# A change to a kernel

A Trainium2 kernel in raw Bass. Each change is traced through the code before it is run; then its result is given, and at the end why.

## The inputs

From the reference program:

~~~python
D_MODEL = 1024
BATCH = 1
SEQ = 256
DEPTH = 1
M_HEADS = 4
M_HEAD_DIM = 128
M_WIDTH = M_HEADS * M_HEAD_DIM
M_CONV = 4
M_CHUNK = 64
A_HEADS = 8
A_HEAD_DIM = 64
A_WIDTH = A_HEADS * A_HEAD_DIM
MOBA_BLOCK = 256
MOBA_TOPK = 3
Q_BLOCK = 64
ROPE_THETA = 10000.0
D_FF = ((8 * D_MODEL + 3 * 256 - 1) // (3 * 256)) * 256
N_MOD = 6
IN_SPLITS = (M_WIDTH, M_WIDTH, M_WIDTH, M_WIDTH, M_HEADS, M_HEADS, A_WIDTH, A_WIDTH, A_WIDTH, D_MODEL, D_MODEL)
D_IN = 4 * M_WIDTH + 2 * M_HEADS + 3 * A_WIDTH + 2 * D_MODEL
F_GATE_OFFSET = 4 * M_WIDTH + M_HEADS
RMS_EPS = 1e-6
POOL_WINDOWS = (2, 4, 8, 16)
N_POOL_GROUPS = len(POOL_WINDOWS)
POOL_GROUP_DIM = D_MODEL // 8
POOL_WIDTH = N_POOL_GROUPS * POOL_GROUP_DIM
SSD_WIDTH = D_MODEL
SSD_HEAD_DIM = 64
SSD_HEADS = SSD_WIDTH // SSD_HEAD_DIM
SSD_GROUPS = 2
HEADS_PER_GROUP = SSD_HEADS // SSD_GROUPS
SSD_STATE = 128
SSD_CONV = 4
SSD_CHUNK = 128
CONV_DIM = SSD_WIDTH + 2 * SSD_GROUPS * SSD_STATE
PEER_HEADS = 8
D_KEY = 256
def setup_inputs(seed=0):
    out = dict(first_inputs(seed))
    for name, value in second_inputs(seed + 1).items():
        if name != "x":
            out[name + "_2"] = value
    return out
def setup_inputs(seed=0):
    import zlib
    import numpy as np
    out = dict(_drawn_inputs(seed))
    spreads = {}
    factors = {'ada_b': 2.704,
     'norm1_g': 8.0,
     'norm2_g': 7.099,
     'conv_b': 64.0,
     'm_norm_g': 8.0,
     'norm_mix_2': 6.003,
     'norm_ffn_2': 22.064,
     'pool_b_2': 8.0,
     'pool_scale_2': 3.61,
     'conv_b_2': 21.836,
     'd_skip_2': 200.0,
     'ssd_norm_2': 36.118,
     'norm_final_2': 25.711}
    for name, (base, spread) in spreads.items():
        noise = np.random.default_rng([zlib.crc32(name.encode()), seed]).standard_normal(out[name].shape)
        drawn = base * np.exp(spread * noise) if base else spread * noise
        out[name] = jnp.asarray(drawn.astype(out[name].dtype))
    for name, factor in factors.items():
        out[name] = (out[name] * factor).astype(out[name].dtype)
    return out
~~~

## The kernel

This version passes the check below. Parts that the changes do not touch are left out, as marked.

~~~python
from contextlib import ExitStack, contextmanager
import concourse.bass as bass
from concourse import mybir
F32 = mybir.dt.float32
F32R = mybir.dt.float32r
F16 = mybir.dt.float16
I32 = mybir.dt.int32
U32 = mybir.dt.uint32
ALU = mybir.AluOpType
ACT = mybir.ActivationFunctionType
AX = mybir.AxisListType
P = 128
T = 256
NT = T // P
D = 1024
KC = D // P
MH, MD = 4, 128
# ... lines 18 to 51 left out
SLOTS = 4
HALF = 512
RING_A = (("tok_v", 4), ("gates", 1), ("mixers", 40), ("ssq2", 1), ("gate", 22),
          ("ssq_both", 1), ("win2_pool", 4), ("win2_z", 8), ("ssd_decay", 16), ("x_scale", 1), ("ssq_ssd", 1), ("ssq_ffn", 1), ("query", 16),
          ("experts", 128))
RING_D = (("ssq1", 1), ("tok_qk", 4), ("qk", 8), ("attn_scores", 8), ("m_decay", 4), ("gate_cols", 1), ("m_scores", 4),
          ("m_out", 4), ("ymT", 4), ("proj", 16), ("wout", 8), ("up", 22), ("down", 4), ("dt", 1), ("xbc", 12), ("dt_cols", 1),
          ("xs_tok", 4), ("pool", 4), ("cb", 2), ("ssd", 8), ("wout2", 4), ("scores", 16), ("picksT", 4))
BANKS = 4
# ... lines 61 to 70 left out
    at, n = {}, 0
    for name, count in stages:
        at[name] = n
        n += count
    return at
A_AT, D_AT = starts(RING_A), starts(RING_D)
# ... lines 77 to 92 left out
    before = {c: c.n for c in per}
# ... lines 94 to 102 left out
        self.eng, self.sem, self.count = eng, sem, Count()
# ... lines 104 to 107 left out
class Fill:
    def __init__(self, pe, psum, ready, drained):
        self.pe, self.psum, self.ready, self.drained, self.count = pe, psum, ready, drained, Count()
    def bank(self):
        n = self.count.n
        self.count.n += 1
        assert n >= BANKS or self.count.loop is None
        if n >= BANKS:
            self.pe.wait_ge(self.drained, self.count.value(BANKS))
        return self.psum[:, n % BANKS, :]
    def full(self, ins):
        ins.then_inc(self.ready, 1)
class Empty:
    def __init__(self, eng, psum, ready, drained):
        self.eng, self.psum, self.ready, self.drained, self.count = eng, psum, ready, drained, Count()
    def bank(self):
        n = self.count.n
        self.count.n += 1
        self.eng.wait_ge(self.ready, self.count.value())
        return self.psum[:, n % BANKS, :]
    def free(self, ins, settle=False):
# ... lines 129 to 131 left out
def two_mixers_program(nc, x, c, c_2, pos, cols_in, bias_tok, pool_w, keys, ada, ada2, gates, tok, feat, proj,
                       wout, gateup, down, dt, win2, wout2, query, expert_down, expert_up, out):
    with ExitStack() as ctx:
        def sb(name, shape, dt=F32):
            return ctx.enter_context(nc.sbuf_tensor(name, shape, dt))
        sems = {}
        def sem(name):
            if name not in sems:
                sems[name] = ctx.enter_context(nc.semaphore(name))
            return sems[name]
        psA = ctx.enter_context(nc.psum_tensor("psA", [P, BANKS, 512], F32))
# ... lines 143 to 146 left out
        def at_place(name, at, n, dt=F32):
            return nc.alloc_sbuf_tensor_at(name, [P, n], dt, offset=map_at + 4 * at)
        RAW, HI, LO, X_AT, M_AT, H_AT, ARENA = 0, 4096, 6144, 8192, 10240, 12288, 16384
        raw = at_place("raw", RAW, SLOTS * 1024)
        w_hi = at_place("w_hi", HI, SLOTS * HALF, F32R)
        w_lo = at_place("w_lo", LO, SLOTS * HALF, F32R)
        xT = at_place("xT", X_AT, KC * T)[:, :].rearrange("p (k t) -> p k t", t=T)
# ... lines 154 to 158 left out
        ident = sb("ident", [P, P])
        ones = sb("ones", [P, P])
# ... lines 161 to 163 left out
        mods = sb("mods", [P, 2, 48])
        scale_cols = sb("scale_cols", [P, 2, KC])
        eps = sb("eps", [P, 1])
# ... lines 167 to 236 left out
        after = ADA_SLOTS * D + 2 * D
        keysT = part(arena, after, 16, NK)
        z2T = part(arena, after + 2048, 24, T)
        at = after + 2048 + 24 * T
# ... lines 241 to 250 left out
        xn2 = part(arena, at, KC, T)
# ... lines 252 to 276 left out
        r_i, r_f, r_abs, r_e, r_u, r_t, r_l, r_s = [row(i) for i in range(8)]
        rows_1 = psA[:, (A_AT["ssq_both"] + 1) % BANKS, :]
        rows_2 = psA[:, (A_AT["ssq_both"] + 2) % BANKS, :]
# ... lines 280 to 282 left out
        mx = part(small, 16, 16)
        nmx = part(small, 32, 16)
        sums = part(small, 48, 16)
        rsums = part(small, 64, 16)
        m_stat = part(small, 80, 5, NT * MH)
# ... lines 288 to 293 stand in the diff
        one_root = part(small, 233, 1)
# ... lines 295 to 302 stand in the diff
        iota_k = rms[:, P:2 * P]
        top_v = part(late, 0, NT * QH, TOPK)
        pick_a = part(late, 256, NT * QH, TOPK)
        pick_b = part(late, 512, NT * QH, TOPK)
        idx = part(late, 768, NT * QH, 2, TOPK)
# ... lines 308 to 320 left out
        GROUPS = 2
# ... lines 322 to 332 left out
        raw_full = [sem(f"raw_full{s}") for s in range(SLOTS)]
        ada_full = [sem(f"ada_full{s}") for s in range(2 * KC)]
        raw_first_full = [sem(f"raw_first_full{s}") for s in range(SLOTS)]
        hi_ready, lo_ready, half_used, ada_used = sem("hi_ready"), sem("lo_ready"), sem("half_used"), sem("ada_used")
        a_ready, a_drained = sem("a_ready"), sem("a_drained")
        d_ready, d_drained = sem("d_ready"), sem("d_drained")
        block = ctx.enter_context(nc.Block())
        @block.sync
        def _(sp):
# ... lines 342 to 345 left out
            for z in range(2):
                sp.dma_start(xT[:, 4 * z:4 * z + 4, :], x[:, 4 * z:4 * z + 4, :]).then_inc(sem(f"x_in{z}"), 16)
            units, adas = Count(), Count()
            def load(src, width=1024):
                n = units.n
                units.n += 1
                if n >= 2 * SLOTS:
                    v = 2 * (n - (SLOTS if n >= 3 * SLOTS else 2 * SLOTS)) + 2
                    sp.wait_ge(lo_ready, v if units.loop is None else units.loop * 2 + v)
                own_place = SLOTS <= n < 2 * SLOTS
                dst = (raw_first if own_place else raw)[:, n % SLOTS * 1024:(n % SLOTS + 1) * 1024]
                if width < 1024:
                    dst = dst.rearrange("p (a n) -> p a n", n=width)
# ... lines 359 to 365 left out
            def stream(src, n, beside=None):
                turns, rest = divmod(n, 4)
# ... lines 368 to 439 left out
        def _(pool):
# ... lines 441 to 451 left out
            halves = Count()
# ... lines 453 to 461 left out
            def sum_heads():
# ... lines 463 to 465 left out
                nc.gpsimd.tensor_tensor(xn2[:, 0, :], xn2[:, 0, :], xn2[:, 1, :], ALU.add).then_inc(sem("y_sums"), 1)
            for first, n in ((0, DVE_FIRST), (DVE_LAST, MIX_FIRST + 2 - DVE_LAST),
# ... lines 468 to 471 left out
                elif first:
                    pool.wait_ge(lo_ready, halves.n)
# ... lines 474 to 482 left out
            for j in range(2):
                nc.gpsimd.tensor_tensor(mT[:, j, :], U[:, KC + j, :], rinv[:, :], ALU.mult).then_inc(sem("y_first_pair"), 1)
        @block.scalar
        def _(act):
            A = Empty(act, psA, a_ready, a_drained)
# ... lines 488 to 495 left out
            nc.scalar.copy(bias_hi[rows, :], bias_rows[rows, 0:512]).then_inc(sem("bias_hi"), 1)
            halves = Count()
            def next_stage():
                next_stage.n += 1
            next_stage.n = 0
            def split_half():
                n = halves.n
                halves.n += 1
                if n >= SLOTS:
                    act.wait_ge(half_used, halves.value(SLOTS) + next_stage.n)
                if 8 <= n < 16 and n % 2 == 0:
                    act.wait_ge(raw_first_full[n // 2 % SLOTS], 16)
                elif n % 2 == 0:
                    at = 16 * (n // 8 + (1 if n < 8 else 0))
                    act.wait_ge(raw_full[n // 2 % SLOTS], at if halves.loop is None else halves.loop * 2 + at)
                nc.scalar.copy(w_hi[:, n % SLOTS * HALF:(n % SLOTS + 1) * HALF], raw_half(n)).then_inc(hi_ready, 1)
            def split(n_units=1):
                for _ in range(2 * n_units):
                    split_half()
            def table_of_roots():
                nc.scalar.activation(one_root, eps[:, 0:1], ACT.Sqrt)
            def square(src, sq, j, n, ready, signal):
                act.wait_ge(*ready)
                nc.scalar.activation(sq[:, j:j + n, :], src[:, j:j + n, :], ACT.Square,
                                     scale=D ** -0.5).then_inc(sem(signal), 1)
# ... lines 521 to 531 stand in the diff
                    nc.scalar.activation(roots[:, 1, :], sums[:, 1, :], ACT.Sqrt,
# ... lines 533 to 542 stand in the diff
                    nc.scalar.activation(h_hi[:, j, :], sq[:, j, :], ACT.Identity, bias=shifts[:, j:j + 1],
                                         scale=1.0).then_inc(sem("h_hi"), 1)
                    if j == split_behind:
                        split_half()
            norm_modulated.n = 0
            act.wait_ge(sem("eps_set"), 1)
            for k in range(KC // 2):
                act.wait_ge(sem(f"x_in{k // 2}"), 16)
                nc.scalar.activation(xn[:, 2 * k:2 * k + 2, :], xT[:, 2 * k:2 * k + 2, :], ACT.Square,
# ... lines 552 to 557 left out
            act.wait_ge(d_ready, D_AT["ssq1"] + 1)
            nc.scalar.activation(rms[:, :], psD[:, D_AT["ssq1"] % BANKS, 0:T], ACT.Sqrt,
                                 bias=eps[:, 0:1]).then_inc(d_drained, 1)
            def first_h(j):
                act.wait_ge(ada_used, 2 * j + 2)
                nc.scalar.activation(scale_cols[:, 0, j:j + 1], mods[:, 0, KC + j:KC + j + 1], ACT.Identity,
                                     bias=scale_b[:, j:j + 1], scale=col("norm1", j))
                own(nc.scalar.activation(mods[:, 0, j:j + 1], mods[:, 0, j:j + 1], ACT.Identity,
                                         bias=col("ada_b", j), scale=1.0))
# ... lines 567 to 569 left out
                nc.scalar.copy(h_hi[:, j, :], xn[:, j, :]).then_inc(sem("h_hi"), 1)
# ... lines 571 to 584 left out
            def log1p_exp(k, between=None):
# ... lines 586 to 592 left out
                nc.scalar.activation(r_l[0:n, :], r_u[0:n, :], ACT.Ln).then_inc(sem("row_ln"), 1)
# ... lines 594 to 600 left out
            def qk_bias(j):
# ... lines 602 to 605 left out
                nc.scalar.activation(b[:, T:2 * T], b[:, 0:T], ACT.Identity,
                                     bias=col("b_feat", j)).then_inc(sem("qk_biased"), 1)
# ... lines 608 to 612 left out
            def m_silu(first):
                for j in range(first, first + 4):
                    act.wait_ge(d_drained, D_AT["qk"] + j + 1)
                    nc.scalar.activation(convT[:, j, :], convT[:, j, :], ACT.Silu,
                                         bias=col("conv_b", j)).then_inc(sem("m_qk"), 1)
# ... lines 618 to 653 left out
            for u in range(8, Z_N):
                split_half()
                A.free(nc.scalar.activation(zT[:, u, :], A.bank()[:, 0:T], ACT.Identity,
                                            bias=col("b_feat", u)))
# ... lines 658 to 674 left out
            def upper_m(j):
                act.wait_ge(d_drained, D_AT["proj"] + 2 * j + 2)
                nc.scalar.copy(h_hi[:, j, :], mT[:, j, :]).then_inc(sem("m_hi"), 1)
# ... lines 678 to 684 left out
            for j in range(KC):
                if j < KC - 1:
                    split(1)
                square(xT[:, :, :], xn, j, 1, (d_drained, D_AT["wout"] + j + 1), "x_squared")
            split(1)
            norm_modulated("ssq2", xn, mods[:, 0, 3 * KC:4 * KC])
            def f_upper(j):
                act.wait_ge(d_drained, j + (D_AT["up"] + 1))
                nc.scalar.copy(f_hi[:, j, :], fT[:, j, :]).then_inc(sem("f_hi"), 1)
# ... lines 694 to 700 left out
            with repeat(act, 5, {A.count: 4, halves: 16}) as i:
# ... lines 702 to 704 left out
            f_upper(FC - 1)
            for at, n, src in ((0, T, mask_st[:, :]), (T, P, mask_st[:, 0:P])):
                nc.scalar.copy(mask_r[:, at:at + n], src).then_inc(sem("decay_consts"), 1)
            nc.scalar.copy(ident_r, ident[:, :]).then_inc(sem("decay_consts"), 1)
            for at in (0, P, 2 * P):
                nc.scalar.copy(u_rows[:, at:at + P], mask_st[:, P:T]).then_inc(sem("decay_consts"), 1)
# ... lines 711 to 722 stand in the diff
            log1p_exp(1, split_half)
            def xbc_silu(j):
                act.wait_ge(d_drained, D_AT["xbc"] + j + 1)
                nc.scalar.activation(xbcT[:, j, :], xbcT[:, j, :], ACT.Silu,
                                     bias=col("conv_b2", j)).then_inc(sem("xbc"), 1)
            split_half()
            split(6)
# ... lines 730 to 732 left out
            for at, n in ((0, 0), (T, P)):
                nc.scalar.copy(u_rows[0:SH, at:at + T - n], r_u[0:SH, n:T]).then_inc(sem("u_upper"), 1)
# ... lines 735 to 738 left out
            def upper_mix(j):
                nc.scalar.copy(mix_hi[:, j, :], mixT[:, j, :]).then_inc(sem("mix_hi"), 1)
# ... lines 741 to 745 left out
            for j in range(KC):
                split(1)
                A.free(nc.scalar.activation(z2T[:, Z2_Z + j, :], A.bank()[:, 0:T], ACT.Silu))
                if j >= KC - NPOOL + 1:
                    act.wait_ge(d_drained, D_AT["pool"] + j - (KC - NPOOL))
                    upper_mix(j - (KC - NPOOL + 1))
            act.wait_ge(d_drained, D_AT["dt_cols"] + 1)
            for h in range(SH):
                if h >= 4:
                    act.wait_ge(d_ready, D_AT["ssd"] + (h - 4) // 2 + 1)
                b = A.bank()
                nc.scalar.activation(ssd_w[:, h % 4, 0:T], b[:, 0:T], ACT.Exp, bias=s_cols[:, 0, 0, h:h + 1])
                A.free(nc.scalar.activation(ssd_w[:, h % 4, T:3 * P], b[:, T:3 * P], ACT.Exp,
                                            bias=s_cols[:, 0, 1, h:h + 1]))
                if h == 3:
                    act.wait_ge(d_drained, D_AT["pool"] + NPOOL)
                    upper_mix(NPOOL - 1)
            next_stage()
            table_of_roots()
            squares(mixT[:, NPOOL:MIXC, :], xn2, lambda k: (d_drained, D_AT["ssd"] + 2 * k + 2), "y_squares")
            split(1)
            A.count.n += 1
            nc.scalar.activation(rms[:, :], A.bank()[:, 0:T], ACT.Sqrt, bias=eps[:, 0:1]).then_inc(sem("y_roots"), 1)
            split(1)
            for j in range(NPOOL, MIXC):
                act.wait_ge(sem("ssd_normed"), j - NPOOL + 1)
# ... lines 772 to 781 stand in the diff
                b = A.bank()
                if j >= 4:
                    act.wait_ge(d_ready, D_AT["scores"] + j - 4 + 1)
                A.free(nc.scalar.copy(xn2[:, j % 4, :], b[:, 0:T]))
            act.wait_ge(d_drained, D_AT["scores"] + 2 * QH)
            next_stage()
            def activate(dst):
                split(1)
                A.free(nc.scalar.activation(dst, A.bank()[:, 0:T], ACT.Gelu))
            with repeat(act, EARLY // 4, {A.count: 4, halves: 8}) as i:
# ... lines 792 to 811 left out
            for j in range(EARLY + 8, P - LATE):
# ... lines 813 to 815 left out
                if P - LATE - 6 <= j < P - LATE - 2:
                    if j == P - LATE - 6:
                        act.wait_ge(sem("picked"), 1)
                    for _ in range(2):
                        e = P - LATE + EARLY + 2 * ones_n.n
                        ones_n.n += 1
                        nc.scalar.copy(arena[:, e * T:(e + 2) * T],
                                       ones[:, :].unsqueeze(1).broadcast_to([P, 4, P])).then_inc(sem("last_ones"), 1)
# ... lines 824 to 832 left out
            def u_upper(j, slot):
                nc.scalar.copy(u_hi[:, slot, :], U[:, j, :]).then_inc(sem("u_hi"), 1)
# ... lines 835 to 864 left out
            for h in range(2):
                act.wait_ge(sem("y_banks"), 2 * h + 1)
                nc.scalar.copy(y_tok[:, 0, h * HALF:(h + 1) * HALF], psA[:, 2 * h, :]).then_inc(sem("y_first"), 1)
# ... lines 868 to 875 left out
            nc.scalar.activation(roots[:, 0, :], psA[:, 0, 0:2 * NT].rearrange("p (t c) -> p c t", c=2)[:, 0, :],
                                 ACT.Sqrt, bias=eps[:, 0:1]).then_inc(sem("final_roots"), 1)
            act.wait_ge(sem("final_rows"), 2)
            nc.scalar.copy(rinv[:, :], psA[:, 2, 0:T]).then_inc(sem("final_copied"), 1)
        @block.vector
        def _(dve):
            Dr = Empty(dve, psD, d_ready, d_drained)
# ... lines 883 to 885 left out
            V.memset(eps[:, :], EPS).then_inc(sem("eps_set"), 1)
# ... lines 887 to 890 left out
            def ada_block(which, j, c=None):
# ... lines 892 to 897 left out
                V.scalar_tensor_tensor(out=block, in0=block, scalar=1.0,
                                       in1=c_row[:, which, :] if c is None else c, op0=ALU.mult, op1=ALU.mult,
                                       accum_out=mods[:, which, bass.ds(j, 1)]).then_inc(ada_used, 1)
            lows = Count()
            def lower_half():
# ... lines 903 to 905 left out
                w = slice(n % SLOTS * HALF, (n % SLOTS + 1) * HALF)
                V.tensor_tensor(w_lo[:, w], raw[:, n % 8 * HALF:(n % 8 + 1) * HALF], w_hi[:, w].bitcast(F32),
                                ALU.subtract).then_inc(lo_ready, 1)
            def lower_weights(n_units=1):
                for _ in range(2 * n_units):
                    lower_half()
            def ada_bias(which, lo, hi, bias, blocks):
                dve.wait_ge(ada_used, blocks)
                own(V.tensor_tensor(mods[:, which, lo * KC:hi * KC], mods[:, which, lo * KC:hi * KC],
                                    col(bias, lo * KC, (hi - lo) * KC), ALU.add))
# ... lines 916 to 936 stand in the diff
                                           in1=inverse, op0=ALU.mult, op1=ALU.mult).then_inc(sem(signal), 1)
            def norm_modulated(name, xn_, gain, shift):
                inverse = inverse_root(name)
                for j in range(KC + 1):
                    if j < KC:
                        V.scalar_tensor_tensor(out=xn_[:, j, :], in0=xT[:, j, :], scalar=gain[:, j:j + 1],
                                               in1=inverse, op0=ALU.mult,
                                               op1=ALU.mult).then_inc(sem("xn_ready"), 1)
                    if j >= 1:
                        norm_modulated.n += 1
                        dve.wait_ge(sem("h_hi"), norm_modulated.n)
# ... lines 948 to 954 stand in the diff
                V.tensor_tensor(dst, src, upper.bitcast(F32), ALU.subtract).then_inc(sem(signal), 1)
            dve.wait_ge(sem("pos_in"), 16)
            own(V.tensor_copy(posf, pos_i[:, :]))
            for t in range(NT):
                own(V.tensor_scalar(trig[:, 2, t, :], col("inv_freq", 0, 32), posf[:, t:t + 1], None, ALU.mult))
# ... lines 960 to 976 left out
            V.tensor_copy(block_r[rows, :], ident[rows, 0:TOK_BLOCKS]).then_inc(sem("bias_lo"), 1)
# ... lines 978 to 986 left out
            def inverted(j):
                V.tensor_tensor(xn[:, j, :], xT[:, j, :], rinv[:, :], ALU.mult).then_inc(sem("x_inverted"), 1)
# ... lines 989 to 992 left out
            for j in range(KC):
# ... lines 994 to 997 left out
                if j == 0:
                    dve.wait_ge(d_drained, D_AT["ssq1"] + 1)
# ... lines 1000 to 1007 left out
            for b in range(2):
                for t in range(NT):
                    bank = Dr.bank()
                    turned = bank.rearrange("p (g d) -> p g d", d=32)
                    dst = toks[:, t, b * 512:(b + 1) * 512]
# ... lines 1013 to 1046 left out
            def conv_pair(j, dst, weights, at, biased=None):
                w = COLS[weights][0]
                banks = []
# ... lines 1050 to 1054 left out
                for back in range(CONV):
                    for k in range(2):
                        tap = cols[:, w + (j + k) * CONV + CONV - 1 - back:w + (j + k) * CONV + CONV - back]
                        if back == 0:
                            ins = V.tensor_scalar(dst[:, j + k, :], banks[k], tap, None, ALU.mult)
                        else:
                            dve.wait_ge(own.sem, own.count.value(1 if back < CONV - 1 else 1 - k))
                            ins = V.scalar_tensor_tensor(out=dst[:, j + k, back:T], in0=banks[k][:, 0:T - back],
# ... lines 1063 to 1117 left out
            for h in range(MH):
                b = Dr.bank()[:, 0:2 * (MD + 1)].rearrange("p (t d) -> p t d", t=NT)
                own(V.tensor_copy(nd[:, 2 * h:2 * h + 2, :], b))
                for t in range(NT):
                    ins = V.tensor_tensor_reduce(xn[:, 0, t * MD:(t + 1) * MD], b[:, t, 0:MD], nd[:, 2 * h + t, 0:MD],
# ... lines 1123 to 1146 left out
            for j in range(MH):
                dve.wait_ge(a_drained, MIXER_BANKS["attn", j] + 1)
# ... lines 1149 to 1154 left out
            dve.wait_ge(d_drained, D_AT["ymT"] + MH)
# ... lines 1156 to 1172 left out
            lower_m(KC - 2)
            lower_m(KC - 1)
            ada_bias(0, 2, 3, "ada_b", 24)
            def residual(j, bank, gate_col):
                return V.scalar_tensor_tensor(out=xT[:, j, :], in0=bank, scalar=gate_col[:, j:j + 1],
                                              in1=xT[:, j, :], op0=ALU.mult, op1=ALU.add)
# ... lines 1179 to 1185 stand in the diff
                V.tensor_tensor(xn[:, 0, :], xn[:, 0, :], xn[:, j, :], ALU.add).then_inc(sem("x_added"), 1)
                dve.wait_ge(sem("x_added"), j)
            for j in range(KC):
                if j == 6:
                    ada_bias(0, 3, 5, "ada_b", 40)
                    gains(0, 1, 4, "norm2")
                Dr.free(residual(j, Dr.bank()[:, 0:T], mods[:, 0, 2 * KC:3 * KC]), settle=True)
# ... lines 1193 to 1196 left out
                if j == KC - 2:
                    lows.n = 2 * DVE_FIRST
                    dve.wait_ge(lo_ready, lows.n)
# ... lines 1200 to 1205 left out
            V.tensor_scalar(both[:, 1, :], both[:, 1, :], EPS, None, ALU.add).then_inc(sem("both_w"), 1)
# ... lines 1207 to 1209 left out
            def up_chunk(j, behind=True):
                b = Dr.bank()
                dve.wait_ge(a_drained, j + (A_AT["gate"] + 1))
# ... lines 1213 to 1225 left out
            V.tensor_tensor(picks_r, ident[:, 0:SH], ident[:, LOW_ROWS:LOW_ROWS + SH],
# ... lines 1227 to 1230 left out
                lower_weights()
            ada_bias(0, 5, 6, "ada_b", 78)
            ada_bias(1, 0, 5, "ada_b2", 88)
            gains(1, 0, 1, "norm_mix")
            own(V.tensor_tensor(scale_cols[:, 0, :], scale_cols[:, 0, :], col("normf", 0, KC), ALU.mult))
            gains(1, 1, 4, "norm_ffn")
# ... lines 1237 to 1243 stand in the diff
                    settle=True)
            def pool_consts():
                own(V.memset(inv_t[:, 0, :], 1.0))
                own(V.tensor_tensor_scan(inv_t[:, 1, :], inv_t[:, 0, :], inv_t[:, 0, :], 0.0, ALU.add, ALU.max))
                own(V.memset(pool_a[:, :, 0:16], 0.0))
                own(V.memset(pool_b[:, :, 0:16], 0.0))
                own(V.reciprocal(inv_t[:, 0, :], inv_t[:, 1, :]))
# ... lines 1251 to 1278 left out
            def pool_sums(g):
                if g == 0:
                    dve.wait_ge(a_drained, A_AT["win2_pool"] + NPOOL)
# ... lines 1282 to 1324 left out
            inverse = inverse_root("ssq_ssd")
# ... lines 1326 to 1402 left out
            def one_hots(t):
# ... lines 1404 to 1407 left out
                first, second = hot[:, n % GROUPS, 0, :, :], hot[:, n % GROUPS, 1, :, :]
# ... lines 1409 to 1473 left out
            for h in range(2):
                dve.wait_ge(sem("y_banks"), 2 * h + 2)
                V.tensor_copy(y_tok[:, 1, h * HALF:(h + 1) * HALF], psA[:, 2 * h + 1, :]).then_inc(sem("y_second"), 1)
                for k in range(2 * h, 2 * h + 2):
                    dve.wait_ge(sem("y_turned"), k + 1)
                    for z in range(2):
                        residual(2 * k + z, psD[:, k, z * T:(z + 1) * T],
                                 mods[:, 1, 5 * KC:6 * KC]).then_inc(sem("x_final"), 1)
            dve.wait_ge(sem("final_roots"), 1)
            V.reciprocal(inverses[:, 0, :], roots[:, 0, :]).then_inc(sem("final_inverse"), 1)
            dve.wait_ge(sem("final_rows"), 1)
            dve.wait_ge(sem("x_final"), KC)
            for j in range(2, KC):
                V.scalar_tensor_tensor(out=mT[:, j, :], in0=xT[:, j, :], scalar=col("norm_final", j),
                                       in1=psA[:, 1, 0:T], op0=ALU.mult, op1=ALU.mult).then_inc(sem("y_ready"), 1)
        @block.tensor
        def _(pe):
            A = Fill(pe, psA, a_ready, a_drained)
            Dr = Fill(pe, psD, d_ready, d_drained)
            mm = nc.tensor.matmul
            halves = Count()
            norms = Count()
            def half():
                n = halves.n
                halves.n += 1
                pe.wait_ge(lo_ready, halves.value())
                s = slice(n % SLOTS * HALF, (n % SLOTS + 1) * HALF)
                return w_hi[:, s], w_lo[:, s]
            def begun(ins):
                if halves.n > 1:
                    ins.then_inc(half_used, 1)
            def stage_ends():
                pe.drain().then_inc(half_used, 1)
            def product(o, w, m, start, stop, opens=False):
                first = mm(o, w[0], m[0], start=start, stop=False, skip_group_check=True)
                if opens:
# ... lines 1510 to 1540 stand in the diff
                        pe.wait_ge(*ready(first + k))
                    done = product(b[:, 0:T], [part_[:, k * P:(k + 1) * P] for part_ in w],
                                   [part_[:, first + k, :] for part_ in rhs],
                                   start=first + k == 0, stop=last and k == 3, opens=k == 0)
                return done
            def unit(R, rhs, ready=None, beside=None):
                b = R.bank()
                for h in range(2):
                    done = half_blocks(b, half(), rhs, 4 * h, h == 1, ready)
                    if h == 1:
                        R.full(done)
                    if beside:
                        beside(h)
            def keep_clock(bank, n):
                for _ in range(n):
                    mm(bank[:, T:T + P], ones[:, :], ident[:, :], start=True, stop=True)
            def two_units(R0, R1, banks, rhs, ready):
                n = halves.n
                halves.n += 4
                def product_of(u, j):
                    h = n + 2 * u + j // 4
                    s = h % SLOTS * HALF + j % 4 * P
                    if j % 4 == 0:
                        pe.wait_ge(lo_ready, h + 1)
# ... lines 1565 to 1568 left out
                    second = mm(o, w[0], m[1], start=False, stop=False, skip_group_check=True)
                    third = mm(o, w[1], m[0], start=False, stop=j == KC - 1, skip_group_check=True)
                    return first, second, third
                for j in range(KC):
                    pe.wait_ge(*ready(j))
                    first, _, third = product_of(0, j)
                    if j % 4 == 0:
                        first.then_inc(half_used, 1)
                    if j == KC - 1:
                        R0.full(third)
                    first, second, third = product_of(1, j)
                    if j == KC - 1:
                        first.then_inc(half_used, 1)
                        second.then_inc(half_used, 1)
                        R1.full(third)
            def columns(R, n, rhs, second=None, ends=True, ready=None):
                per = 4 if second is None else 8
                turns, rest = divmod(n, per)
# ... lines 1587 to 1601 left out
            def row_unit(banks, rhs, first, last, R, between=None):
                for h in range(2):
                    w = half()
                    for k in range(4):
                        n = 4 * h + k
                        if first and n % 2 == 0:
                            banks.append(R.bank())
                        done = product(banks[n // 2][:, (n % 2) * T:(n % 2 + 1) * T],
                                       [part_[:, k * P:(k + 1) * P] for part_ in w], rhs,
                                       start=first and n % 2 == 0, stop=last, opens=k == 0)
                        if last and n % 2 == 1:
# ... lines 1613 to 1618 stand in the diff
                    pe.wait_ge(*ready(k))
# ... lines 1620 to 1632 stand in the diff
            def tok_bank(R, block):
                b = R.bank()
                rows = slice(0, TOK_BLOCKS)
                for part_ in (bias_hi, bias_lo):
                    mm(b, block_r[rows, block:block + 1].broadcast_to([TOK_BLOCKS, P]), part_[rows, :],
                       start=part_ is bias_hi, stop=False, skip_group_check=True)
                return b
            pe.wait_ge(sem("c_one"), 1)
            for k in range(2):
                mm(c_banks[:, k * 512:(k + 1) * 512], ones[0:1, :], c_one[:, k * 512:(k + 1) * 512],
# ... lines 1643 to 1645 left out
            banks = [[tok_bank(A, 2) for _ in range(NT)]]
            pe.wait_ge(sem("x_sums"), 1)
            Dr.full(mm(ssq_bank[:, 0:T], ones[:, :], xn[:, 0, :], start=True, stop=True))
            banks = [[tok_bank(Dr, 0) for _ in range(NT)], [tok_bank(Dr, 1) for _ in range(NT)]] + banks
# ... lines 1650 to 1675 left out
            def turn_qk(j):
                pe.wait_ge(d_drained, D_AT["tok_qk"] + 2 * NT)
# ... lines 1678 to 1683 left out
            def attn_scores(h):
                pe.wait_ge(a_drained, MIXER_BANKS["qkT", 2 * (h // 2) + 1] + 1)
# ... lines 1686 to 1706 left out
            def attn_out(pr):
                b = A.bank()
                for z in range(2):
                    h = 2 * pr + z
                    pe.wait_ge(a_drained, MIXER_BANKS["probsT", h] + 1)
# ... lines 1712 to 1717 left out
            def m_out(h):
                pe.wait_ge(d_drained, D_AT["m_scores"] + h + 1)
                pe.wait_ge(a_drained, A_AT["tok_v"] + 2 * NT)
# ... lines 1721 to 1747 left out
            with repeat(pe, 2, {halves: 8, Dr.count: 8}):
                for _ in range(8):
                    b = Dr.bank()
                    y = [part_[:, _ % 2 * 4:_ % 2 * 4 + 4, :] for part_ in (y_hi, y_lo)]
                    ready = (lambda k: (sem("y_lo"), 4 + k + 1)) if _ == 0 else None
                    Dr.full(half_blocks(b, half(), y, 0, True, ready))
            stage_ends()
            columns(Dr, 8, h_parts, ready=lambda k: (sem("m_lo"), k + 1))
            b = A.bank()
            first_banks = [A.bank(), Dr.bank()]
            keep_clock(first_banks[1], 2)
            pe.wait_ge(sem("x_added"), KC - 2)
            mm(b[:, 0:T], ones[:, :], xn[:, 0, :], start=True, stop=False)
            pe.wait_ge(sem("x_squared"), KC)
            A.full(mm(b[:, 0:T], ones[:, :], xn[:, KC - 1, :], start=False, stop=True))
            keep_clock(first_banks[0], 18)
            two_units(A, Dr, first_banks, h_parts, lambda k: (sem("h_lo"), KC + k + 1))
            columns(A, 42, h_parts, Dr)
# ... lines 1766 to 1773 stand in the diff
                pe.wait_ge(sem("dt_rows"), 1)
                b = Dr.bank()
                for k, src in ((0, r_u), (1, r_i)):
                    for t in range(NT):
                        at = (k * NT + t) * SH
                        last = nc.tensor.transpose(b[:, at:at + SH], src[0:SH, t * P:(t + 1) * P],
                                                   ident[0:SH, 0:SH])
                Dr.full(last)
            def turn_xs(j):
                t, side = divmod(j, 2)
# ... lines 1784 to 1801 left out
            behind = {0: (dt_cols,), 1: (turn_xs, 0), 2: (turn_xs, 1), 3: (turn_xs, 2), 4: (turn_xs, 3),
# ... lines 1803 to 1815 left out
            def ssd_pair(j):
                pe.wait_ge(sem("ssd_w"), j + 1)
                b = Dr.bank()
                for z in range(2):
# ... lines 1820 to 1822 left out
                    mm(o[:, 0:T], xs_tok[:, 0, h * SP:(h + 1) * SP], w[:, 0:T], start=True, stop=False,
                       skip_group_check=True)
                    last = mm(o[:, P:T], xs_tok[:, 1, h * SP:(h + 1) * SP], w[:, T:3 * P], start=False, stop=True,
                              skip_group_check=True)
                Dr.full(last)
# ... lines 1828 to 1832 left out
                cb(g)
            for h in range(2, 4):
                ssd_decay(h)
            for j in range(KC):
                if j < KC - 2:
# ... lines 1838 to 1851 stand in the diff
                b = Dr.bank()
                for t in range(NT):
# ... lines 1854 to 1861 stand in the diff
                    unit(A, h_parts)
                if j == 2 * QH - 1:
                    stage_ends()
                if j >= 1:
                    key_scores(j - 1)
# ... lines 1867 to 1869 left out
            for src in [picked[:, z, :] for z in range(3)] + [low_over_high]:
                b = Dr.bank()
                for t in range(NT):
                    last = nc.tensor.transpose(b[:, t * P:(t + 1) * P], src[:, t * P:(t + 1) * P], ident[:, :])
# ... lines 1874 to 1902 left out
            def expert(j, n, first=False):
                pe.wait_ge(sem("u_lo"), n)
                u = (u_hi[:, j % 4, :], u_lo[:, j % 4, :])
                for h in range(2):
                    w = half()
                    for t in range(NT):
                        if first:
                            late_unit = P - BANKS + (2 * h + t - A_AT["experts"] - P) % BANKS
                            pe.wait_ge(a_drained, A_AT["experts"] + late_unit + 1)
# ... lines 1912 to 1959 left out
def kernel(**inputs):
# ... lines 1961 to 1972 left out
        for src, to in at:
# ... lines 1974 to 1984 left out
    down = a["expert_down_2"][0].reshape(P, P, KC, P)
    down = np.ascontiguousarray(down.transpose(1, 3, 2, 0)).reshape(P, P, D)
# ... lines 1987 to 2002 left out
    for name, (at, width) in COLS.items():
# ... lines 2004 to 2036 left out
~~~

## The check

Each version is built for the chip and then run in the instruction-level simulator with its race detector on. The run must end, and the outputs must be finite and agree with the reference within bounds. A version can fail by a data race, a semaphore race, a deadlock, NaN or inf, wrong values, a read of memory that it has not written, or a refusal by the build. The simulator fills memory that was never written with NaN and refuses most reads of bytes that still belong to an earlier tile.

## Change 1, to the kernel above

~~~diff
--- before.py
+++ after.py
@@ -288,6 +288,7 @@
         s_cols = part(small, 128, 2, NT, SH)
         a_col = part(small, 192, 2)
         both_w = part(small, 208, KC, 2)
+        sum_rows = r_l[0:2, :]
         roots = part(small, 224, 2, NT)
         inverses = part(small, 228, 2, NT)
         eps_both = part(small, 232, 1)
@@ -295,8 +296,6 @@
         posf = part(small, 200, 2)
         rinv = sb("rinv", [P, T])
         rms = sb("rms", [P, T])
-        inv_diag = rms[:, :].rearrange("p (t n) -> p t n", t=NT)
-        x_diag = rinv[:, :].rearrange("p (t n) -> p t n", t=NT)
         pos_i = sb("pos_i", [P, NT], I32)
         scores = part(arena, 28672, NT, 2 * QH, NK)
         eq = part(arena, 28672, TOPK, NT * QH, TOPK)
@@ -521,11 +520,23 @@
             def squares(src, sq, ready, signal="sq_ready"):
                 for k in range(KC // 2):
                     square(src, sq, 2 * k, 2, ready(k), signal)
+            def residual_squares(last_bank, n):
+                for k in range(KC // 2 - 1):
+                    square(xT[:, :, :], xn2, 2 * k, 2, (d_drained, last_bank - 2 + k), "sq_ready")
+                square(xT[:, :, :], xn2, KC - 2, 1, (sem("x_seventh"), n), "sq_ready")
+                square(xT[:, :, :], xn2, KC - 1, 1, (d_drained, last_bank + 1), "sq_ready")
+            def copy_sums(name, n):
+                act.wait_ge(sem("row_sums"), n)
+                nc.scalar.copy(sum_rows, psA[0:2, A_AT[name] % BANKS, 0:T]).then_inc(sem("sums_copied"), 1)
             def roots_of(name):
-                if name == "ssq_both":
+                if name in ("ssq_both", "ssq_ffn"):
                     A.count.n += 1
                     act.wait_ge(a_ready, A_AT[name] + 1)
                     b = psA[:, A_AT[name] % BANKS, :]
+                if name == "ssq_ffn":
+                    nc.scalar.activation(roots[:, 0, :], b[:, 0:2 * NT].rearrange("p (t c) -> p c t", c=2)[:, 0, :],
+                                         ACT.Sqrt, bias=eps[:, 0:1]).then_inc(sem("roots"), 1)
+                elif name == "ssq_both":
                     sums = b[:, 0:2 * NT].rearrange("p (t c) -> p c t", c=2)
                     nc.scalar.activation(roots[:, 0, :], sums[:, 0, :], ACT.Sqrt,
                                          bias=eps[:, 0:1]).then_inc(sem("x_roots"), 1)
@@ -533,10 +544,10 @@
                                          bias=eps_both).then_inc(sem("roots"), 1)
                 else:
                     A.free(nc.scalar.activation(rms[:, :], A.bank()[:, 0:T], ACT.Sqrt, bias=eps[:, 0:1]))
-            def norm_modulated(name, sq, shifts, ready=None, split_behind=None):
-                if ready:
-                    squares(xT[:, :, :], sq, ready)
+            def norm_modulated(name, sq, shifts, behind=None, split_behind=None):
                 roots_of(name)
+                if behind:
+                    behind()
                 for j in range(KC):
                     norm_modulated.n += 1
                     act.wait_ge(sem("xn_ready"), norm_modulated.n)
@@ -711,12 +722,12 @@
             next_stage()
             with repeat(act, 5, {halves: 8}):
                 split(4)
-            split(1)
+            split_half()
             table_of_roots()
-            squares(xT[:, :, :], xn2, lambda k: (d_drained, D_AT["down"] + k + 1))
-            split(1)
-            next_stage()
-            norm_modulated("ssq_both", xn2, mods[:, 1, 0:KC], split_behind=6)
+            residual_squares(D_AT["down"] + 3, 1)
+            copy_sums("ssq_both", 1)
+            split_half()
+            norm_modulated("ssq_both", xn2, mods[:, 1, 0:KC], lambda: (split(1), next_stage()), split_behind=6)
             split_half()
             split(1)
             nc.scalar.activation(a_col[0:SH, 0:1], col("a_log", parts=SH), ACT.Exp).then_inc(sem("a_exp"), 1)
@@ -772,10 +783,12 @@
                 upper_mix(j)
                 if j in (5, 7, 9):
                     split(1)
-            split(6)
-            squares(xT[:, :, :], xn2, lambda k: (d_drained, D_AT["wout2"] + k + 1))
-            split(1)
-            norm_modulated("ssq_ffn", xn2, mods[:, 1, 3 * KC:4 * KC])
+            split(5)
+            split_half()
+            residual_squares(D_AT["wout2"] + 3, 2)
+            copy_sums("ssq_ffn", 2)
+            split_half()
+            norm_modulated("ssq_ffn", xn2, mods[:, 1, 3 * KC:4 * KC], lambda: split(1))
             next_stage()
             for j in range(2 * QH):
                 split(1)
@@ -916,21 +929,17 @@
             def gains(which, k, vec, name):
                 own(V.scalar_tensor_tensor(out=scale_cols[:, k, :], in0=mods[:, which, vec * KC:(vec + 1) * KC],
                                            scalar=1.0, in1=col(name, 0, KC), op0=ALU.add, op1=ALU.mult))
-            def diagonal(dst, root_cols, inverse_cols, signal):
-                own(V.reciprocal(inverse_cols, root_cols))
-                for t in range(NT):
-                    V.tensor_scalar(dst[:, t, :], ident[:, :], inverse_cols[:, t:t + 1], None,
-                                    ALU.mult).then_inc(sem(signal), 1)
             def inverse_root(name):
-                if name != "ssq_both":
-                    inverse = rinv[:, :] if name != "ssq_ssd" else psA[:, A_AT[name] % BANKS, T:2 * T]
-                    dve.wait_ge(*((sem("y_roots"), 1) if name == "ssq_ssd" else (a_drained, A_AT[name] + 1)))
-                    own(V.reciprocal(inverse, rms[:, :]))
-                    return inverse
-                dve.wait_ge(sem("roots"), 1)
-                diagonal(inv_diag, roots[:, 1, :], inverses[:, 1, :], "inv_diag")
-                dve.wait_ge(sem("inv_rows"), 1)
-                return psA[:, A_AT[name] % BANKS, T:2 * T]
+                if name in ("ssq_both", "ssq_ffn"):
+                    c, n = (1, 1) if name == "ssq_both" else (0, 2)
+                    dve.wait_ge(sem("roots"), n)
+                    V.reciprocal(inverses[:, c, :], roots[:, c, :]).then_inc(sem("inverted"), 1)
+                    dve.wait_ge(sem("inv_rows"), n)
+                    return psA[:, A_AT[name] % BANKS, T:2 * T]
+                inverse = rinv[:, :] if name != "ssq_ssd" else psA[:, A_AT[name] % BANKS, T:2 * T]
+                dve.wait_ge(*((sem("y_roots"), 1) if name == "ssq_ssd" else (a_drained, A_AT[name] + 1)))
+                own(V.reciprocal(inverse, rms[:, :]))
+                return inverse
             def scaled(dst, src, gain, inverse, signal):
                 for j in range(KC):
                     V.scalar_tensor_tensor(out=dst[:, j, :], in0=src[:, j, :], scalar=gain[:, j:j + 1],
@@ -948,7 +957,8 @@
                         V.scalar_tensor_tensor(out=h_lo[:, j - 1, :], in0=xn_[:, j - 1, :],
                                                scalar=shift[:, j - 1:j], in1=h_hi[:, j - 1, :].bitcast(F32),
                                                op0=ALU.add, op1=ALU.subtract).then_inc(sem("h_lo"), 1)
-                if name == "ssq_both":
+                if name in ("ssq_both", "ssq_ffn"):
+                    dve.wait_ge(sem("xn_ready"), norm_modulated.n)
                     dve.sem_inc(a_drained, 1)
             norm_modulated.n = 0
             def lower(dst, src, upper, signal):
@@ -1179,7 +1189,9 @@
             def residual_all(gate_col):
                 for k in range(BANKS):
                     b = Dr.bank()
-                    residual(2 * k, b[:, 0:T], gate_col)
+                    ins = residual(2 * k, b[:, 0:T], gate_col)
+                    if k == BANKS - 1:
+                        ins.then_inc(sem("x_seventh"), 1)
                     Dr.free(residual(2 * k + 1, b[:, T:2 * T], gate_col), settle=True)
             def add_square(j):
                 dve.wait_ge(sem("x_squared"), j + 1)
@@ -1237,7 +1249,7 @@
             residual_all(mods[:, 0, 5 * KC:6 * KC])
             norm_modulated("ssq_both", xn2, scale_cols[:, 0, :], mods[:, 1, 0:KC])
             dve.wait_ge(sem("x_roots"), 1)
-            diagonal(x_diag, roots[:, 0, :], inverses[:, 0, :], "x_diag")
+            V.reciprocal(inverses[:, 0, :], roots[:, 0, :]).then_inc(sem("x_inverse"), 1)
             S = slice(0, SH)
             own(V.memset(r_s[S, :], 0.0))
             Dr.free(V.tensor_scalar(r_f[S, :], Dr.bank()[S, 0:T], col("dt_bias", parts=SH), None, ALU.add),
@@ -1510,31 +1522,25 @@
                     begun(first)
                 mm(o, w[0], m[1], start=False, stop=False, skip_group_check=True)
                 return mm(o, w[1], m[0], start=False, stop=stop, skip_group_check=True)
-            def inverse_rows(o, diag, signal, n):
+            def inverse_rows(o, c):
                 for t in range(NT):
-                    pe.wait_ge(sem(signal), n + t + 1)
-                    last = mm(o[:, t * P:(t + 1) * P], ones[:, :], diag[:, t, :], start=True, stop=True)
+                    last = mm(o[:, t * P:(t + 1) * P], inverses[:, c, t:t + 1].broadcast_to([P, P]), ident[:, :],
+                              start=True, stop=True)
                 return last
-            def ssq(src):
-                b = A.bank()
+            def ssq_columns(b, src, weights, n):
                 for j in range(KC):
-                    if j % 2 == 0:
+                    if j % 2 == 0 or j == KC - 1:
                         norms.n += 1
                         pe.wait_ge(sem("sq_ready"), norms.n)
-                    last = mm(b[:, 0:T], ones[:, :], src[:, j, :], start=j == 0, stop=j == KC - 1)
+                    last = mm(b[0:2, 0:T], weights(j), src[:, j, :], start=j == 0, stop=j == KC - 1)
+                last.then_inc(sem("row_sums"), 1)
+                pe.wait_ge(sem("sums_copied"), n)
+                for t in range(NT):
+                    last = nc.tensor.transpose(b[:, 2 * t:2 * t + 2], sum_rows[:, t * P:(t + 1) * P], ident[0:2, 0:2])
                 A.full(last)
-            def ssq_both(src, weights, between):
-                b = A.bank()
-                for j in range(KC):
-                    if j % 2 == 0:
-                        norms.n += 1
-                        pe.wait_ge(sem("sq_ready"), norms.n)
-                    for t in range(NT):
-                        last = mm(b[:, 2 * t:2 * t + 2], src[:, j, t * P:(t + 1) * P], weights[:, j, :],
-                                  start=j == 0 and t == 0, stop=j == KC - 1, skip_group_check=True)
-                A.full(last)
-                between()
-                inverse_rows(b[:, T:2 * T], inv_diag, "inv_diag", 0).then_inc(sem("inv_rows"), 1)
+            def inverse_spread(b, c, n):
+                pe.wait_ge(sem("inverted"), n)
+                inverse_rows(b[:, T:2 * T], c).then_inc(sem("inv_rows"), 1)
             def half_blocks(b, w, rhs, first, last, ready=None):
                 for k in range(4):
                     if ready is not None:
@@ -1613,6 +1619,28 @@
                             R.full(done)
                     if between and h == 1:
                         between()
+            def last_rows(banks, rhs, at):
+                n = halves.n
+                halves.n += 4
+                for j in range(KC):
+                    for u in range(2):
+                        h = n + 2 * u + j // 4
+                        s = h % SLOTS * HALF + j % 4 * P
+                        if j % 4 == 0:
+                            pe.wait_ge(lo_ready, h + 1)
+                        w = [part_[:, s:s + P] for part_ in (w_hi, w_lo)]
+                        m = [part_[:, at + u, :] for part_ in rhs]
+                        o = banks[j // 2][:, (j % 2) * T:(j % 2 + 1) * T]
+                        first = mm(o, w[0], m[0], start=False, stop=False, skip_group_check=True)
+                        second = mm(o, w[0], m[1], start=False, stop=False, skip_group_check=True)
+                        third = mm(o, w[1], m[0], start=False, stop=u == 1, skip_group_check=True)
+                        if u == 0 and j % 4 == 0:
+                            first.then_inc(half_used, 1)
+                        if u == 1 and j == KC - 1:
+                            first.then_inc(half_used, 1)
+                            second.then_inc(half_used, 1)
+                    if j % 2 == 1:
+                        Dr.full(third)
             def row_blocks(n, rhs, ready, in_second=None):
                 banks = []
                 def one(k, first=False, last=False, between=None):
@@ -1620,13 +1648,14 @@
                     row_unit(banks, [part_[:, k, :] for part_ in rhs], first, last, Dr, between)
                 one(0, first=True)
                 one(1, between=in_second)
-                turns, rest = divmod(n - 3, 4)
+                turns, rest = divmod(n - 4, 4)
                 with repeat(pe, turns, {halves: 8}) as i:
                     for j in range(4):
                         one(i * 4 + (j + 2))
                 for j in range(rest):
                     one(turns * 4 + 2 + j)
-                one(n - 1, last=True)
+                pe.wait_ge(*ready(n - 1))
+                last_rows(banks, rhs, n - 2)
                 stage_ends()
             pe.wait_ge(sem("consts"), 1)
             h_parts = (h_hi, h_lo)
@@ -1766,8 +1795,11 @@
             row_blocks(FC, (f_hi, f_lo), lambda k: (sem("f_lo"), k + 1))
             pe.wait_ge(sem("both_w"), 1)
             first_banks = [Dr.bank(), Dr.bank()]
-            ssq_both(xn2, both_w, lambda: keep_clock(first_banks[0], 5))
-            keep_clock(first_banks[0], 7)
+            b = A.bank()
+            ssq_columns(b, xn2, lambda j: both_w[:, j, :], 1)
+            keep_clock(first_banks[0], 3)
+            inverse_spread(b, 1, 1)
+            keep_clock(first_banks[0], 6)
             two_units(Dr, Dr, first_banks, h_parts, lambda k: (sem("h_lo"), 2 * KC + k + 1))
             columns(Dr, XBC - 1, h_parts, ends=False)
             def dt_cols():
@@ -1838,14 +1870,20 @@
                     ssd_decay(2 * j + 4)
                     ssd_decay(2 * j + 5)
                 elif j == KC - 1:
-                    A.full(inverse_rows(A.bank(), x_diag, "x_diag", 0))
+                    pe.wait_ge(sem("x_inverse"), 1)
+                    A.full(inverse_rows(A.bank(), 0))
                 ssd_pair(j)
             def ssq_heads():
                 b = A.bank()
                 pe.wait_ge(sem("y_sums"), 1)
                 A.full(mm(b[:, 0:T], ones[:, :], xn2[:, 0, :], start=True, stop=True))
             row_blocks(MIXC, (mix_hi, mix_lo), lambda k: (sem("mix_lo"), k + 1), ssq_heads)
-            ssq(xn2)
+            b = A.bank()
+            first_banks = [A.bank(), A.bank()]
+            ssq_columns(b, xn2, lambda j: ones[:, 0:2], 2)
+            keep_clock(first_banks[0], 3)
+            inverse_spread(b, 0, 2)
+            keep_clock(first_banks[0], 6)
             pe.wait_ge(sem("keys_in"), 16)
             def key_scores(j):
                 pe.wait_ge(a_drained, A_AT["query"] + j + 1)
@@ -1854,8 +1892,6 @@
                     last = mm(b[:, t * NK:(t + 1) * NK], xn2[:, j % 4, t * P:(t + 1) * P], keysT[:, j, :],
                               start=True, stop=True)
                 Dr.full(last)
-            first_banks = [A.bank(), A.bank()]
-            keep_clock(first_banks[0], 16)
             two_units(A, A, first_banks, h_parts, lambda k: (sem("h_lo"), 3 * KC + k + 1))
             for j in range(1, 2 * QH):
                 if j >= 2:
~~~

### Trace

1. Hunks in order.
 - Names: `sum_rows = r_l[0:2, :]` added; `inv_diag` (on `rms`) and `x_diag` (on `rinv`) removed.
 - ACT: `residual_squares`, `copy_sums`, a PSUM-column path in `roots_of` for "ssq_ffn", and a `behind` argument in `norm_modulated`.
 - ACT call sites: splits around the two norms regrouped.
 - DVE: `diagonal` removed; `inverse_root` increments `inverted`; `norm_modulated` now ends "ssq_ffn" too with a `sem_inc` on `a_drained`; `x_seventh`; `x_inverse`.
 - PE: `inverse_rows` by broadcast, `ssq_columns`, `inverse_spread`, `last_rows`, `row_blocks` ending with two interleaved units, and the call sites.

2. `sum_rows`. `r_l` is bound above the new line. ACT writes it in `copy_sums`, PE transposes it after `sums_copied`, and `log1p_exp(1)` overwrites it on ACT only after `roots_of` waited `a_ready`, which the transposes raise. The placement of `row(i)` is left out, so overlays cannot be tested.

3. Squares. For "down", the pair waits are `D_AT["down"]+3-2+k`, that is +1, +2, +3, the old values. The seventh waits `x_seventh` 1, raised by residual 6 (k=3); the eighth waits `D_AT["down"]+4`. That gives five `sq_ready` increments. PE waits at j=0,2,4,6,7, also five, so `norms.n` ends at 5 and then 10. For "wout2", `x_seventh` is 2 at the second call. Counts agree.

4. Row sums. Stationary `both_w[:, j, :]` is [128,2] and moving is [128,256], so the output is `b[0:2, 0:T]`. ACT copies it after `row_sums` 1 (then 2). Could the transposes overwrite columns still being read? `pe.wait_ge(sem("sums_copied"), n)` stands before them. Each transposes [2,128] into [128,2] at columns 0:2 and 2:4, the layout `"p (t c) -> p c t"` expects. Nothing accumulates there, so clearing bits over the bank does no harm. Legal and ordered.

5. Inverse rows. The stationary is `inverses[:, c, t:t+1].broadcast_to([P, P])` against `ident`, giving inv[n] in every row. `tok_bank` already uses a stride-0 stationary. Does PE write columns T:2T while ACT reads the bank? `inverted` follows `roots`, raised by the last ACT read in both norms. The Trainium skill's PSUM page makes the hazard bank × quadrant, and this chain separates the two accesses. `x_inverse` replaces the two diagonal increments; PE waits for it before reading `inverses[:, 0, :]`.

6. `last_rows`, FC=22: `divmod(18, 4)` is 4 turns and rest 2, so units 0, 1, 2..17, 18, 19, then 20 and 21. MIXC=12: two turns, 2..9, then 10, 11. Halves for down are 40..43. At j=0, u0 needs 40 and u1 needs 42; at j=4, 41 and 43. `half_used` rises at j=0 (39 released), at j=4 (40 finished), twice at j=7 in u1 (41 and 42 finished), then by the drain (43). That is five, the old total. Half 43 reuses slot 1, freed by the j=0 increment. `Dr.full(third)` at odd j uses u1's last product. No cycle here.

7. ACT splits. After 40 halves in the loop (4..43), one `split_half` takes 44, needing 40, which is released before any drain. Half 45 comes after the copy and 46, 47 in `behind`, then `next_stage()`: 44 halves as before. Wout2: 2+6+10+1=19 plus the first two splits' remaining halves resolves as two units, three units, five units and a half, 21 in all.

8. That sum in step 7 is muddled: 4+6+10+1=21, taking halves 4..24; half 24 needs 20, released at j=4. Then 1+2 makes 24. Whether DVE must lower half 45 before the down residual depends on `DVE_LAST`, left out; no finding.

9. A ring. Starts are ssq_both 68, ssq_ssd 98, ssq_ffn 99, query 100. PE takes banks 99, 100, 101 before the columns; the waits are at most `a_drained` 98, raised by earlier drains. No wait there depends on the new chain.

10. Who raises `a_drained` for 99? Formerly ACT, by `A.free(... rms ...)`, in ACT's own order ahead of the query copies. Now DVE does: after `h_lo` 8 is issued come `dve.wait_ge(sem("xn_ready"), norm_modulated.n)` and `dve.sem_inc(a_drained, 1)`. Is that increment ordered before ACT's first query drain?
 - ACT's drain waits `a_ready`, from `two_units`, which waits `h_lo` 32. That increment comes from the DVE instruction before `sem_inc`, so it does not cover `sem_inc`.
 - The printed ACT lines between are `next_stage()` and `split(1)`, with waits on `half_used` and raw loads; none is on a DVE event after `h_lo`.
 - PE's `key_scores(0)` waits `a_drained` 101 from base 99. DVE's increment plus query 0 meets it. Whether different increments can meet the wait is not settled here.

11. Was this already so for "ssq_both"? There the next A drains come behind `columns(Dr, XBC - 1, ...)`, whose Dr banks need drains that DVE makes after its `sem_inc`. That route is absent for queries 0 and 1. The added `xn_ready` wait proves the bank's reads finished; it does not order the increment against ACT.

12. Data harm? In `key_scores(j)` at most one counted increment is DVE's, so query j is drained either way. Bank 103 (index 3) reuses ssq_ffn's bank, but PE has passed `h_lo` 32, later than DVE's reads. Values stay right.

13. Weighing. The arithmetic, half accounting and new operands hold on printed lines. The one flaw suspected is the increment of `a_drained` by two engines without order between them, met at `key_scores(0)`. It alters no value, so a detector that only follows data would let it by; one that checks semaphore waits might report it. The forecast is a semaphore race, with moderate doubt.

Verdict before the run: it fails with a semaphore race (chance of passing: 45 in 100).

### Result

The version deadlocked.

~~~text
DeadlockException: Deadlock detected!
simulate(): machine quiescent with 7 timeline(s) still parked — deadlock:
  Core 0: DVE waits for an instruction of its own.
  The program has branches, so an instruction said to be still to come may never run.
  Core 0: DVE is stuck at I-4486 (EventSemaphore, just before kernel.py:1252): xn_ready (Sem183) is 16 and must be >= 24. DVE I-4785 (TensorScalarPtr, kernel.py:951) would add 1, but comes 173 instructions after this wait, on the same engine; 7 more instructions would add to it.
  Core 0: ACT is stuck at I-2119 (Activation, kernel.py:600): row_abs (Sem163) is 1 and must be >= 2. DVE I-4494 (TensorScalarPtr, kernel.py:1040) would add 1, but comes 5 instructions after I-4486, where DVE is stuck.
  Core 0: PE is stuck at I-8930 (RegisterAlu, just before kernel.py:1520): d_drained (Sem131) is 88 and must be >= 89. DVE I-4492 (TensorScalarPtr, kernel.py:1255) would add 1, but comes 4 instructions after I-4486, where DVE is stuck; 55 more instructions would add to it.
  Core 0: PL is stuck at I-1062 (TensorTensor, kernel.py:458): hi_ready (Sem124) is 262 and must be >= 263. ACT I-2122 (TensorCopy, kernel.py:510) would add 1, but comes 2 instructions after I-2119, where ACT is stuck; 169 more instructions would add to it.
  Core 0: SP is stuck at I-11670 (FusedRegOps, just before kernel.py:358): lo_ready (Sem125) is 262 and must be >= 264. PL I-1054 (TensorTensor, kernel.py:458) adds 1 on each pass of its loop, and PL is stuck in that loop at I-1062; 43 more instructions would add to it.
~~~

## Trying a fix

DVE stops in the "ssq_both" call: `xn_ready` is 16, but 24 is required, and its next increment comes 173 instructions later on DVE. The added wait uses DVE's `norm_modulated.n`, which counts `h_hi`. `h_hi` also has the eight increments of `first_h`; `xn_ready` has only those of "ssq2" and "ssq_both", 16. The wait thus lies KC too high, here and for "ssq_ffn". ACT's `row_abs`, PE's `d_drained`, and likely the PL and SP waits, follow. The repair must subtract KC. Behind it stands step 10's unordered `a_drained` increment. Raising `a_drained` before the last `h_lo` instruction orders it through `h_lo`, PE and `a_ready` before both query drains.

~~~diff
--- before.py
+++ after.py
@@ -955,10 +955,10 @@
                         norm_modulated.n += 1
                         dve.wait_ge(sem("h_hi"), norm_modulated.n)
+                        if j == KC and name in ("ssq_both", "ssq_ffn"):
+                            dve.wait_ge(sem("xn_ready"), norm_modulated.n - KC)
+                            dve.sem_inc(a_drained, 1)
                         V.scalar_tensor_tensor(out=h_lo[:, j - 1, :], in0=xn_[:, j - 1, :],
                                                scalar=shift[:, j - 1:j], in1=h_hi[:, j - 1, :].bitcast(F32),
                                                op0=ALU.add, op1=ALU.subtract).then_inc(sem("h_lo"), 1)
-                if name in ("ssq_both", "ssq_ffn"):
-                    dve.wait_ge(sem("xn_ready"), norm_modulated.n)
-                    dve.sem_inc(a_drained, 1)
             norm_modulated.n = 0
             def lower(dst, src, upper, signal):
~~~

The waits become 16 and 24, exactly the `xn_ready` increments issued by then. All eight reads of the bank precede the increment, and the last `h_lo` instruction reads no PSUM, so releasing the bank before it is safe. PE's wait for `h_lo` 32 now covers DVE's increment before either query drain. The drain counts are unchanged. The risk is a fault after the old stopping point, in the "wout2" tail or the regrouped splits, where some lines are left out; a pass is still more likely. Chance of passing: 77 in 100.

The patched version passed the check.

The pass confirms that the deadlock is cured; the patched version was not run on a chip. The cause says "The repair must subtract KC". It need not: the `h_hi` wait just before already covers the reads, so the kept `xn_ready` wait is redundant, though it costs no part of the change. The need to move `dve.sem_inc(a_drained, 1)` ahead of the last `h_lo` instruction is not proven.

## Why change 1 failed

The rule comes from the code: a threshold must count the increments of the semaphore it names. Before the change no such wait stood there. The bank was protected for "ssq_both" by the `h_hi` wait: ACT waits for every `xn_ready` of the call before it writes the last block, so DVE's reads are complete before the release.

A chip would hang too (not run): the Trainium skill's page on hangs lists an unsatisfiable semaphore wait as a cause.

The trace in hindsight. Step 10 quoted `dve.wait_ge(sem("xn_ready"), norm_modulated.n)` and step 11 said it "proves the bank's reads finished"; neither put numbers in. It was assumed that DVE's counter counts `xn_ready`.

The printed code could have shown otherwise. `two_units` waits for `h_lo` at `KC + k + 1` for "ssq2" and `2 * KC + k + 1` for "ssq_both", so a first norm of 8 stands ahead in those counts. The DVE line that takes its counter past those first eight is left out; the threshold of 24 in the message, at the end of the second call, shows that the counter stood at 8 before "ssq2". ACT's own `norm_modulated.n`, which does count `xn_ready`, is a separate variable in another function.

Step 13 therefore missed the wait when it spoke of "the one flaw". The forecast of a semaphore race did not come about in the first run, which stopped at "ssq_both", before `key_scores(0)`. The patched version orders the increment ahead of the query drains, so its pass does not tell whether the race that step 10 suspected would have been reported. Step 7's sum of 19 was wrong, though that step ends on the right total of 21; step 8 gave the sum that reaches it.

To carry over. When a change adds a wait that reuses a Python counter kept for another semaphore, count the increments of the semaphore named in the new wait up to that point, including any stage that raises only one of the two.
